# A change to a kernel

A Trainium2 kernel in raw Bass. Each change is traced through the code before it is run; then its result is given, and at the end why.

## The inputs

From the reference program:

~~~python
D_MODEL = 1024
BATCH = 1
SEQ = 512
DEPTH = 2
DEC_BATCH = 8
DEC_SEQ = 8
PAST_LEN = 2048
PAGE_SIZE = 128
N_A = DEPTH // 2
N_B = DEPTH - N_A
D_CONV = D_MODEL
CONV_W = 3
N_HEADS = 16
HEAD_DIM = D_MODEL // N_HEADS
D_ATTN = N_HEADS * HEAD_DIM
Q_BLOCK = 128
EPS = 1e-6
kernel_name = 'yoco_shortconv_forgetting_attn_step'
_drawn_inputs = setup_inputs
def setup_inputs(seed: int = 0) -> dict:
    key = jax.random.key(seed)
    ks = jax.random.split(key, 20)
    n_pages = PAST_LEN // PAGE_SIZE
    n_used = DEC_BATCH * n_pages
    n_pool = n_used + n_used // 4
    nrm = lambda k, shape, s=1.0: s * jax.random.normal(k, shape, jnp.float32)
    page_table = jax.random.permutation(ks[0], n_pool)[:n_used].reshape(DEC_BATCH, n_pages).astype(jnp.int32)
    return {
        'x_prompt': nrm(ks[1], (BATCH, SEQ, D_MODEL)),
        'x_sample': nrm(ks[2], (DEC_BATCH, DEC_SEQ, D_MODEL)),
        'state_conv': nrm(ks[3], (N_A, DEC_BATCH, CONV_W - 1, D_CONV)),
        'cache_k': nrm(ks[4], (n_pool, PAGE_SIZE, N_HEADS, HEAD_DIM)),
        'cache_v': nrm(ks[5], (n_pool, PAGE_SIZE, N_HEADS, HEAD_DIM)),
        'cache_logf': jax.nn.log_sigmoid(2.0 + nrm(ks[6], (n_pool, PAGE_SIZE, N_HEADS))),
        'page_table': page_table,
        'a_norm': 1.0 + nrm(ks[7], (N_A, D_MODEL), 0.02),
        'a_w_in': nrm(ks[8], (N_A, D_MODEL, 4 * D_CONV), D_MODEL ** -0.5),
        'a_conv': nrm(ks[9], (N_A, CONV_W, D_CONV), CONV_W ** -0.5),
        'a_w_out': nrm(ks[10], (N_A, D_CONV, D_MODEL), D_CONV ** -0.5),
        'kv_norm': 1.0 + nrm(ks[11], (D_MODEL,), 0.02),
        'kv_w': nrm(ks[12], (D_MODEL, 2 * D_ATTN + N_HEADS), D_MODEL ** -0.5),
        'kv_fbias': 2.0 + nrm(ks[13], (N_HEADS,), 0.1),
        'k_norm': 1.0 + nrm(ks[14], (HEAD_DIM,), 0.02),
        'b_norm': 1.0 + nrm(ks[15], (N_B, D_MODEL), 0.02),
        'b_w_in': nrm(ks[16], (N_B, D_MODEL, 2 * D_ATTN), D_MODEL ** -0.5),
        'q_norm': 1.0 + nrm(ks[17], (N_B, HEAD_DIM), 0.02),
        'b_w_out': nrm(ks[18], (N_B, D_ATTN, D_MODEL), D_ATTN ** -0.5),
    }
def setup_inputs(seed=0):
    import zlib
    import numpy as np
    out = dict(_drawn_inputs(seed))
    spreads = {}
    factors = {'kv_norm': 2.808, 'k_norm': 2.914, 'b_norm': 8.0, 'q_norm': 8.0}
    for name, (base, spread) in spreads.items():
        noise = np.random.default_rng([zlib.crc32(name.encode()), seed]).standard_normal(out[name].shape)
        drawn = base * np.exp(spread * noise) if base else spread * noise
        out[name] = __import__('jax').numpy.asarray(drawn.astype(out[name].dtype))
    for name, factor in factors.items():
        out[name] = (out[name] * factor).astype(out[name].dtype)
    return out
~~~

## The kernel

This version passes the check below. Parts that the changes do not touch are left out, as marked.

~~~python
from contextlib import ExitStack
import concourse.bass as bass
from concourse import mybir
F32 = mybir.dt.float32
F32R = mybir.dt.float32r
BF16 = mybir.dt.bfloat16
I32 = mybir.dt.int32
ALU = mybir.AluOpType
ACT = mybir.ActivationFunctionType
AX = mybir.AxisListType.X
P = 128
D = 1024
KT = D // P
SEQ = 512
NB = 8
NQ = 8
NS = NB * NQ
TOK = SEQ + NS
H = 16
HD = 64
CONV_W = 3
PAGE = 128
NPG = 16
PAST = NPG * PAGE
QB = SEQ // P
EPS = 1e-6
NT = 5
HALF = 256
TAIL = TOK - HALF
NEG = -1e30
RING = 8
STREAM = 2 * NPG
SLAB = 256
NSLAB = D // SLAB
C_ID, C_ONESB, C_TRI, C_CM, C_NM, C_QD, C_RST, C_ONE = 0, 128, 256, 384, 512, 1024, 1088, 1152
C_ALL = 1153
G_A, G_KV, G_B, G_CONV, G_K, G_Q = 0, 8, 16, 24, 48, 49
G_ALL = 50
def rows(t):
    return P if t < QB else NS
def toks(t):
    return slice(t * P, t * P + rows(t))
EARLY = ((0, 0), (0, 1), (0, 2), (0, 3), (1, 0), (1, 1), (1, 2), (0, 4), (1, 3), (1, 4))
class Chain:
    def __init__(self, eng, sem):
        self.eng, self.sem, self.base, self.n = eng, sem, 0, 0
    def link(self, ins):
        self.n += 1
        ins.then_inc(self.sem, 1)
        self.eng.wait_ge(self.sem, self.base + self.n)
    def loop(self, i, per, done):
        self.base, self.n, self.per = i * per + done, 0, per
    def end(self):
        assert self.n == self.per, (self.n, self.per)
def build(nc, ctx, x_prompt, x_sample, state_conv, cache_k, cache_v, cache_logf, page_table,
# ... lines 56 to 60 left out
    suffix_dram = nc.dram_tensor("suffix_scratch", [NB, H, PAST], F32, kind="Internal").ap()
    f_dram = nc.dram_tensor("f_scratch", [H, TOK], F32, kind="Internal").ap()
    h_dram = nc.dram_tensor("h_scratch", [NT * P, D], F32, kind="Internal").ap()
    at = {"top": nc.sbuf_base + (-nc.sbuf_base) % 32}
    def place(name, shape, dt=F32, over=None):
        n = 4 if dt is not BF16 else 2
        for s in shape[1:]:
            n *= s
        n += (-n) % 32
        off = at["top"] if over is None else over
        if over is None:
            at["top"] += n
        at[name] = off
        return nc.alloc_sbuf_tensor_at(name, shape, dt, offset=off)
    XH = place("xn_high", [P, KT, TOK], F32R)
    XL = place("xn_low", [P, KT, TOK], F32R)
    GH = place("gated_high", [P, KT, TOK], F32R)
    GL = place("gated_low", [P, KT, TOK], F32R)
    WH = place("w_high", [P, 2, KT, P], F32R)
    WL = place("w_low", [P, 2, KT, P], F32R)
    WR = place("w_raw", [P, 2, KT, P])
    ring = place("page_ring", [P, RING, D])
    KTS = [place("k_turned", [P, KT, 2 * PAGE])]
    PTS = place("p_turned", [P, NPG, P])
    KTS.append(place("k_turned_odd", [P, KT, 2 * PAGE], over=at["p_turned"]))
    SS = place("sample_scores", [P, PAST])
    SFX = place("suffix", [P, 2, 512])
    QZ = place("q_spread", [P, NB, KT, 32])
    CT = place("constants", [P, C_ALL])
    QT = place("q_t", [P, SEQ])
    KN_T = place("k_t", [P, TOK])
    VT = place("v_t", [P, TOK])
    SZ = place("silu_z", [P, TOK])
    SQ = place("squares", [P, TOK])
    RR = place("rsqrt", [P, TOK])
    KN = place("k_rows", [P, NT, P])
    VN = place("v_rows", [P, QB, P])
    FB = place("f_broad", [P, 2, SEQ])
    PB = [place("probs", [P, 2, SEQ]), place("probs_odd", [P, 2, SEQ - P], over=at["squares"])]
    PT = place("probs_t", [P, 2, QB, P])
    OPAST = place("o_past", [P, NB, 4 * HD])
    KS = place("ks_t", [P, KT, NS])
    VS = place("vs_rows", [NS, D])
    SZS = place("silu_zs", [P, KT, NS])
    GAIN = place("gains", [P, G_ALL])
    GQ = place("gain_q", [P, 1])
    IDB = place("ident_b", [P, P], BF16)
    CMB = place("causal_b", [P, P], BF16)
    CST = place("conv_tail", [P, KT, 18])
    ST = place("conv_state", [P, KT, 2 * NB])
    LFN = place("logf_rows", [P, NT, H])
    FQN = place("f_rows", [P, QB, H])
    CK = place("f_new", [P, NS])
    CQ = place("f_query", [P, NB])
    TINY = place("tiny", [P, 64])
    WFR = place("wf_raw", [P, KT, H], over=at["squares"])
    WFH = place("wf_high", [P, KT, H], F32R)
    WFL = place("wf_low", [P, KT, H], F32R)
    PTAB = place("page_row", [1, NB * NPG], I32)
    PIDX = place("page_column", [P, 1], I32)
    FBIAS = place("f_bias", [H, 1])
    QC = place("q_current", [P, KT, 32])
    MS = place("max_past", [P, NB])
    LS = place("sum_past", [P, NB])
    assert at["top"] <= nc.sbuf_usable_end, at["top"]
    X = place("residual", [P, NT, D], over=at["page_ring"])
    LF = place("logf_pages", [P, PAGE, H], over=at["page_ring"] + 5 * 4 * D)
    XS = place("x_scaled", [P, D], over=at["page_ring"] + 7 * 4 * D)
    CS = place("logf_sums", [P, H, PAGE], over=at["sample_scores"])
    STN = place("state_rows", [2 * NB, D], over=at["suffix"])
    GR = place("gain_rows", [G_ALL, P], over=at["f_broad"])
    JUNK = place("junk", [P, D], over=at["probs"])
    EXT = place("conv_in", [P, SEQ + 2], over=at["probs"])
    EXTS = place("conv_in_s", [P, NB, NQ + 2], over=at["probs"] + 4 * (SEQ + 8))
    CO = place("conv_rows", [18, D], over=at["probs_t"])
    WHB = place("w_high_b", [P, KT, SLAB], F32R, over=at["k_turned"])
    WLB = place("w_low_b", [P, KT, SLAB], F32R, over=at["p_turned"])
    WHA = WH[:, :, :, :].rearrange("p s k n -> p (s k n)").rearrange("p (k n) -> p k n", k=KT)
    WLA = WL[:, :, :, :].rearrange("p s k n -> p (s k n)").rearrange("p (k n) -> p k n", k=KT)
    WRA = WR[:, :, :, :].rearrange("p s k n -> p (s k n)").rearrange("p (k n) -> p k n", k=KT)
    first_q = [(WHB[:, :, s * P:(s + 1) * P], WLB[:, :, s * P:(s + 1) * P]) for s in range(2)]
    slab_h = [WHA, WHB[:, :, :]]
    slab_l = [WLA, WLB[:, :, :]]
    QF = place("queries", [P, KT, TOK], over=at["gated_high"])
    FA = place("f_raw", [H, TOK], over=at["k_t"])
    FN = place("f_neg", [H, TOK], over=at["v_t"])
    FE = place("f_exp", [H, TOK], over=at["silu_z"])
    FL = place("f_log", [H, TOK], over=at["probs"])
    FT = place("f_sum", [H, TOK], over=at["f_broad"])
    SN = place("new_scores", [P, NB, NS], over=at["suffix"])
    NBI = place("new_bias", [P, NB, NS], over=at["suffix"] + 4 * NB * NS)
    PNT = place("new_probs_t", [NS, NB, P], over=at["probs"])
    OM = place("o_merged", [P, NB, 4 * HD], over=at["sample_scores"])
    GS = place("gated_s", [P, KT, NS], over=at["probs_t"])
    ident = CT[:, C_ID:C_ID + P]
    PS = ctx.enter_context(nc.psum_tensor("psum", [P, 8, 512], F32))
    D0, D1, T0, T1, C0, C1, OP, OS = range(8)
    def sem(name):
        return ctx.enter_context(nc.semaphore(name))
# ... lines 160 to 164 left out
    s_gt, s_gain, s_stt, s_st = sem("gains_turned"), sem("gains_ready"), sem("state_turned"), sem("state_ready")
    s_bf = sem("bf16_consts")
    s_zero, s_rms = sem("q_spread_zero"), sem("rms_ready")
    s_xs, s_xt, s_xh, s_xl = sem("x_scaled"), sem("x_turned"), sem("xn_high_ready"), sem("xn_low_ready")
    a_raw = [sem(f"a_w_loaded{s}") for s in range(2)]
    a_scaled, a_high, a_split = sem("a_w_scaled"), sem("a_w_high"), sem("a_w_split")
    a_proj, a_c, a_v, a_z, a_cvz = sem("a_projected"), sem("a_c_out"), sem("a_v_made"), sem("a_silu"), sem("a_cvz")
    a_cv, a_g, a_gh, a_gl = sem("a_conv"), sem("a_gated"), sem("a_gated_high"), sem("a_gated_low")
    l_raw, l_scaled, l_high, l_split = sem("slab_loaded"), sem("slab_scaled"), sem("slab_high"), sem("slab_split")
    l_tile, l_evac = sem("out_tile"), sem("out_added")
# ... lines 175 to 187 left out
    b_c0, b_c0f, b_c1, b_c1f = sem("score0_full"), sem("score0_free"), sem("score1_full"), sem("score1_free")
# ... lines 189 to 204 left out
    LINKS = dict(dve_a=8, dve_b=10, act_b=2)
# ... lines 206 to 212 left out
    A_ORDER = (1, 2, 3, 0)
    def both(bank):
        return PS[:, bank:bank + 2, 0:HALF], PS[:, bank + 1, HALF:TAIL]
    def prompt2(ap):
        return ap.rearrange("p (a n) -> p a n", a=2)
    def gain(row):
        return GAIN[:, row:row + KT].unsqueeze(2).to_broadcast([P, KT, P])
# ... lines 220 to 233 left out
        def load_a(i, q):
            sp.dma_start(WR[:, q % 2, :, :], w_in[:, :, bass.ds((i + A_ORDER[q] * KT) * P, P)]).then_inc(a_raw[q % 2], 16)
        for q in range(2):
            load_a(0, q)
        def mixer(i, last):
            for q in range(4):
                if last and q >= 2:
                    continue
                sp.wait_ge(a_split, 4 * i + q + 1)
                load_a(i + q // 2, (q + 2) % 4)
# ... lines 244 to 246 left out
        def load_slab(w, col, n):
            sp.dma_start(WRA, w[:, :, bass.ds(col, SLAB)]).then_inc(l_raw, 16)
# ... lines 249 to 257 left out
        def load_suffix(b, c):
            src = suffix_dram[bass.ds(b, 1), :, c * 512:(c + 1) * 512].rearrange("a h n -> (a h) n")
            sp.dma_start(SFX[:, c % 2, :], src.unsqueeze(1).to_broadcast([H, NQ, 512])).then_inc(b_sfx[c % 2], 16)
        load_suffix(0, 0)
        load_suffix(0, 1)
        def load_w(w, col, slot):
            sp.dma_start(WR[:, slot, :, :], w[:, :, bass.ds(col, P)]).then_inc(b_raw[slot], 16)
# ... lines 265 to 275 left out
        def load_page(b, n):
            page = sp.value_load(PTAB[0:1, bass.ds(b * NPG + n % NPG, 1)], min_val=0, max_val=n_pool - 1)
            src = (kpages if n < NPG else vpages)[bass.ds(page, 1), :, :]
            sp.dma_start(ring[:, n % RING, :], src.rearrange("a p n -> (a p) n")).then_inc(b_page[n % RING], 16)
# ... lines 280 to 352 left out
    def _(pool):
# ... lines 354 to 362 left out
        def mixer(i, last):
            for q in range(4):
                if not (last and q >= 2):
                    pool.wait_ge(a_raw[q % 2], (2 * i + q // 2 + 2) * 16)
                    pool.tensor_tensor(WR[:, q % 2, :, :], WR[:, q % 2, :, :], gain(G_A),
                                       ALU.mult).then_inc(a_scaled, 1)
                if q == 2:
                    pool.wait_ge(a_z, i + 1)
                    pool.wait_ge(a_cv, i + 1)
                    pool.tensor_tensor(RR[:, :], RR[:, :], SZ[:, :], ALU.mult).then_inc(a_cvz, 1)
# ... lines 373 to 380 left out
        pool.tensor_tensor(WFR[:, :, :], WFR[:, :, :],
                           GAIN[:, G_KV:G_KV + KT].unsqueeze(2).to_broadcast([P, KT, H]), ALU.mult).then_inc(s_wfs, 1)
        def scale_b(slot, count, g):
            pool.wait_ge(b_raw[slot], 16 * count)
            pool.tensor_tensor(WR[:, slot, :, :], WR[:, slot, :, :], gain(g), ALU.mult).then_inc(b_scaled, 1)
        for n in range(10):
            scale_b(n % 2, n // 2 + 1, G_B if n < KT else G_KV)
# ... lines 388 to 390 left out
        def heads(i, last):
# ... lines 392 to 396 left out
            if not last:
                scale_b(1, 7 + 2 * i, G_KV)
                pool.wait_ge(b_c1, 8 * i + 4)
                pool.tensor_copy(QC[:, :, :].rearrange("p k n -> p (k n)"),
                                 QZ[:, bass.ds(i + 1, 1), :, :].rearrange("p a k n -> p (a k n)")).then_inc(b_qc, 1)
                pool.wait_ge(b_c0, 8 * i + 8)
                pool.wait_ge(b_c1, 8 * i + 8)
                pool.tensor_copy(QT[:, :], QF[:, bass.ds(i + 1, 1), 0:SEQ].rearrange("p a n -> p (a n)")).then_inc(b_qt, 1)
        with pool.Fori(0, NB - 1) as i:
# ... lines 406 to 408 left out
    def _(act):
        ch = Chain(act, s_ch_act)
        def norm(t, phase):
            n = NT * phase + t
            r = rows(t)
            if phase == 0:
                act.wait_ge(s_x[t], 16)
            else:
                act.wait_ge(l_evac, 5 * (NSLAB - 1) + t + 1)
            c = 6 * (t % 2)
            if n >= 2:
                act.wait_ge(s_xs, n - 1)
            ch.link(act.activation(JUNK[0:r, :], X[0:r, t, :], ACT.Square, accum_out=TINY[0:r, 4 + c:5 + c]))
            act.activation(TINY[0:r, 5 + c:6 + c], TINY[0:r, 4 + c:5 + c], ACT.Sqrt, bias=EPSB(r),
                           scale=1.0 / D).then_inc(s_rms, 1)
        def EPSB(r):
            return TINY[0:r, 3:4]
        def norm_high(t, phase):
            n = NT * phase + t
            b = 2 * (n % 3)
            act.wait_ge(s_xt, n + 1)
            src = PS[:, b:b + 2, :].rearrange("p a (k n) -> p (a k) n", k=4)[:, :, 0:rows(t)]
            act.activation(XH[:, :, toks(t)], src, ACT.Copy).then_inc(s_xh, 1)
        for r, v in ((G_K, k_norm), (G_Q, q_norm[0])):
            for e in range(2):
                act.dma_start(GR[r:r + 1, e * HD:(e + 1) * HD], v.unsqueeze(0)).then_inc(s_rows, 16)
        act.dma_start(STN[:, :], state_conv[0].rearrange("b s n -> (b s) n")).then_inc(s_rows, 16)
        act.dma_start(FBIAS[:, :], kv_fbias.unsqueeze(1)).then_inc(s_rows, 16)
        act.dma_start(PTAB[:, :], page_table.rearrange("b g -> (b g)").unsqueeze(0)).then_inc(s_rows, 16)
        act.wait_ge(s_bf, 3)
        norm(0, 0)
        for t in range(NT):
            if t + 1 < NT:
                norm(t + 1, 0)
            norm_high(t, 0)
        def high_a(n, slot):
            act.wait_ge(a_scaled, n + 1)
            act.activation(WH[:, slot, :, :], WR[:, slot, :, :], ACT.Copy).then_inc(a_high, 1)
        for q in range(2):
            high_a(q, q)
        def high_slab(s):
            act.activation(slab_h[s], WRA, ACT.Copy).then_inc(l_high, 1)
        def mixer(i, last):
            for q in range(4):
                act.wait_ge(a_proj, 4 * i + q + 1)
                if not (last and q >= 2):
                    high_a(4 * i + q + 2, q % 2)
                pr, sa = both(2 * q)
                if q == 0:
                    act.wait_ge(a_v, i)
                    act.activation(prompt2(SQ[:, 0:SEQ]), pr, ACT.Copy)
                    act.activation(SQ[:, SEQ:TOK], sa, ACT.Copy).then_inc(a_c, 1)
                if q == 2:
                    act.wait_ge(a_cvz, i)
                    act.activation(prompt2(SZ[:, 0:SEQ]), pr, ACT.Silu)
                    act.activation(SZ[:, SEQ:TOK], sa, ACT.Silu).then_inc(a_z, 1)
                    if last:
                        act.wait_ge(l_raw, 16)
                        high_slab(1)
                if q == 3:
                    act.wait_ge(a_g, i + 1)
                    act.activation(GH[:, bass.ds(i, 1), :].rearrange("p a n -> p (a n)"), VT[:, :],
                                   ACT.Copy).then_inc(a_gh, 1)
        with act.Fori(0, KT - 1) as i:
            mixer(i, False)
        mixer(KT - 1, True)
        for n in range(1, NSLAB):
# ... lines 476 to 479 left out
            if n == 1:
                act.wait_ge(s_wfs, 1)
                act.activation(WFH[:, :, :], WFR[:, :, :], ACT.Copy).then_inc(s_wfh, 1)
        def high_b(n, slot, to=None):
            act.wait_ge(b_scaled, n + 1)
            act.activation(to or WH[:, slot, :, :], WR[:, slot, :, :], ACT.Copy).then_inc(b_high, 1)
        act.wait_ge(l_tile, NT * (NSLAB - 1))
        high_b(0, 0, first_q[0][0])
        high_b(1, 1, first_q[1][0])
        for t in range(NT):
            norm(t, 1)
            if t:
                norm_high(t - 1, 1)
# ... lines 493 to 495 left out
        act.wait_ge(s_ctt, 1)
        act.activation(CO[:, :].rearrange("p (a n) -> p a n", a=2), PS[0:18, 6:8, :], ACT.Copy).then_inc(s_co, 1)
        act.wait_ge(s_fneg, 1)
        ch.link(act.activation(FE[:, :], FN[:, :], ACT.Exp))
        act.activation(FE[:, :], FE[:, :], ACT.Ln, bias=1.0).then_inc(s_fe, 1)
        def query(m, s):
# ... lines 502 to 509 left out
            act.activation(RR[:, 0:SEQ], PS[:, OP, :], ACT.Ln, bias=EPSB(P), scale=1.0 / HD)
            act.activation(RR[:, SEQ:TOK], PS[:, OS, 0:NS], ACT.Ln, bias=EPSB(P), scale=1.0 / HD).then_inc(q_ln, 1)
            act.wait_ge(q_ln, m + 1)
            act.activation(RR[:, :], RR[:, :], ACT.Exp, scale=-0.5).then_inc(q_rr, 1)
# ... lines 514 to 518 left out
        def heads(i, last):
            t0 = [0]
            def turned0(out, src):
                act.wait_ge(b_t0, 24 * i + t0[0] + 1)
                t0[0] += 1
                return act.activation(out, src, ACT.Copy)
            for k in range(NPG):
                c = (k % 2) * PAGE
                if k % 2 == 0 and k >= 4:
                    act.wait_ge((b_c0, b_c1)[k // 2 % 2], 8 * i + k // 4)
                turned0(KTS[k // 2 % 2][:, 0:4, c:c + PAGE],
                        PS[:, T0, :].rearrange("p (k n) -> p k n", k=4)).then_inc(b_t0f, 1)
# ... lines 531 to 571 left out
            def block_exp(r):
                w = (QB - r) * P
                c = 20 + 20 * (r % 2)
                act.wait_ge(b_nbp, 4 * i + r + 1)
                for e in range(2):
                    act.activation(PB[r % 2][:, e, 0:w], PB[r % 2][:, e, 0:w], ACT.Exp, bias=TINY[:, c + 4 + e:c + 5 + e],
                                   accum_out=TINY[:, c + 6 + e:c + 7 + e]).then_inc(b_ep, 1)
            def block_turned(r):
                w = (QB - r) * P
                turned0(PT[:, 0, 0:QB - r, :], PS[:, T0, 0:w].rearrange("p (k n) -> p k n", n=P)).then_inc(b_t0f, 1)
            def gate_log():
                pr, sa = both(D0)
                act.wait_ge(b_proj, KT + 3 * i + 3)
                act.wait_ge(b_gf, i)
                act.activation(prompt2(SZ[:, 0:SEQ]), pr, ACT.Abs)
                ch.link(act.activation(SZ[:, SEQ:TOK], sa, ACT.Abs))
                ch.link(act.activation(SZ[:, :], SZ[:, :], ACT.Exp, scale=-1.0))
                act.activation(SZ[:, :], SZ[:, :], ACT.Ln, bias=1.0).then_inc(b_zl, 1)
# ... lines 590 to 606 left out
            act.activation(OPAST[:, bass.ds(i, 1), :].rearrange("p a n -> p (a n)"), PS[:, OS, 0:4 * HD],
                           ACT.Copy).then_inc(b_sot, 1)
            act.wait_ge(b_gf, i + 1)
            act.activation(GH[:, bass.ds(i, 1), 0:SEQ].rearrange("p a n -> p (a n)"), SQ[:, 0:SEQ],
                           ACT.Copy).then_inc(b_gh, 1)
        with act.Fori(0, NB - 1) as i:
            heads(i, False)
        heads(NB - 1, True)
        act.wait_ge(l_raw, 16 * (NSLAB + 1))
        high_slab(0)
        act.wait_ge(m_exp, 1)
# ... lines 618 to 621 left out
        act.wait_ge(m_t, 1)
        act.activation(PNT[:, 0:4, :], PS[0:NS, T0, :].rearrange("p (k n) -> p k n", k=4), ACT.Copy).then_inc(m_ta, 1)
        act.wait_ge(l_raw, 16 * (NSLAB + 2))
        act.wait_ge(b_used, NPG * NB)
        high_slab(1)
        act.wait_ge(m_gs, 1)
        act.activation(GH[:, :, SEQ:TOK], GS[:, :, :], ACT.Copy).then_inc(m_gh, 1)
        for n in (2, 3):
            act.wait_ge(l_raw, 16 * (NSLAB + n + 1))
            act.wait_ge(l_tile, NT * NSLAB + 4 + 2 * n)
            high_slab(n % 2)
    @block.vector
    def _(dve):
        ch = Chain(dve, s_ch_dve)
        dve.memset(TINY[:, 3:4], EPS).then_inc(s_bf, 1)
        dve.wait_ge(s_const, 16)
        dve.tensor_copy(IDB[:, :], ident).then_inc(s_bf, 1)
        dve.tensor_copy(CMB[:, :], CT[:, C_CM:C_CM + P]).then_inc(s_bf, 1)
        dve.wait_ge(s_gt, 1)
        dve.tensor_copy(GAIN[:, :], PS[:, 6, 0:G_ALL]).then_inc(s_gain, 1)
        dve.wait_ge(s_gain, 1)
        dve.tensor_scalar(GQ[:, :], GAIN[:, G_Q:G_Q + 1], HD ** -0.5, None, ALU.mult)
        dve.wait_ge(s_stt, 1)
        dve.tensor_copy(ST[:, :, :], PS[:, 7, 128:256].rearrange("p (k n) -> p k n", k=KT)).then_inc(s_st, 1)
        def norm_scale(t, phase):
            n = NT * phase + t
            r = rows(t)
            c = 6 * (t % 2) + 4
            v, y, z = TINY[0:r, c:c + 1], TINY[0:r, c + 2:c + 3], TINY[0:r, c + 3:c + 4]
            dve.wait_ge(s_rms, n + 1)
            ch.link(dve.reciprocal(y, TINY[0:r, c + 1:c + 2]))
            ch.link(dve.tensor_scalar(v, v, 1.0 / D, EPS, ALU.mult, ALU.add))
            ch.link(dve.scalar_tensor_tensor(z, y, y, v, ALU.mult, ALU.mult))
            ch.link(dve.tensor_scalar(z, z, -0.5, 1.5, ALU.mult, ALU.add))
            if n:
                dve.wait_ge(s_xt, n)
            dve.tensor_scalar(XS[0:r, :], X[0:r, t, :], y, z, ALU.mult, ALU.mult).then_inc(s_xs, 1)
        def norm_low(t, phase):
            n = NT * phase + t
            b = 2 * (n % 3)
            dve.wait_ge(s_xh, n + 1)
            src = PS[:, b:b + 2, :].rearrange("p a (k n) -> p (a k) n", k=4)[:, :, 0:rows(t)]
            dve.tensor_tensor(XL[:, :, toks(t)], src, XH[:, :, toks(t)].bitcast(F32), ALU.subtract).then_inc(s_xl, 1)
        norm_scale(0, 0)
        for t in range(NT):
            if t + 1 < NT:
                norm_scale(t + 1, 0)
            norm_low(t, 0)
        def low_a(n, slot):
            dve.wait_ge(a_high, n + 1)
            dve.tensor_tensor(WL[:, slot, :, :], WR[:, slot, :, :], WH[:, slot, :, :].bitcast(F32),
                              ALU.subtract).then_inc(a_split, 1)
        for q in range(2):
            low_a(q, q)
        dve.wait_ge(s_lf, 16)
        one = CT[:, C_ONE:C_ONE + 1].to_broadcast([P, PAGE])
        for h in range(H):
# ... lines 679 to 681 left out
        def low_slab(n, s):
            dve.wait_ge(l_high, n + 1)
            dve.tensor_tensor(slab_l[s], WRA, slab_h[s].bitcast(F32), ALU.subtract).then_inc(l_split, 1)
        def mixer(i, last):
            ch.loop(i, LINKS["dve_a"], done)
            for q in range(4):
                if not (last and q >= 2):
                    low_a(4 * i + q + 2, q % 2)
                pr, sa = both(2 * q)
                if q == 1:
                    st = ST[:, bass.ds(i, 1), :].rearrange("p a (b s) -> p (a b) s", b=NB)
                    dve.tensor_copy(EXTS[:, :, 0:2], st)
                    dve.wait_ge(a_c, i + 1)
                    dve.wait_ge(a_proj, 4 * i + 2)
                    dve.tensor_tensor(prompt2(EXT[:, 2:SEQ + 2]), pr, prompt2(SQ[:, 0:SEQ]), ALU.mult)
                    dve.tensor_tensor(EXTS[:, :, 2:NQ + 2], sa.rearrange("p (b q) -> p b q", b=NB),
                                      SQ[:, SEQ:TOK].rearrange("p (b q) -> p b q", b=NB), ALU.mult).then_inc(a_v, 1)
                    dve.wait_ge(a_v, i + 1)
                    dve.wait_ge(a_g, i)
                    ch.link(dve.tensor_copy(CST[:, bass.ds(i, 1), 0:2].rearrange("p a n -> p (a n)"), EXT[:, SEQ:SEQ + 2]))
                    ch.link(dve.tensor_copy(
                        CST[:, bass.ds(i, 1), 2:18].rearrange("p a (b s) -> p (a b) s", b=NB), EXTS[:, :, NQ:NQ + 2]))
                    cvp = RR[:, 0:SEQ]
                    cvs = RR[:, SEQ:TOK].rearrange("p (b q) -> p b q", b=NB)
                    for j in range(CONV_W):
                        w = GAIN[:, bass.ds(G_CONV + j * KT + i, 1)]
                        if j == 0:
                            ch.link(dve.tensor_scalar(cvp, EXT[:, 0:SEQ], w, None, ALU.mult))
                            ch.link(dve.tensor_scalar(cvs, EXTS[:, :, 0:NQ], w, None, ALU.mult))
                        else:
                            ch.link(dve.scalar_tensor_tensor(cvp, EXT[:, j:j + SEQ], w, cvp, ALU.mult, ALU.add))
                            ins = dve.scalar_tensor_tensor(cvs, EXTS[:, :, j:j + NQ], w, cvs, ALU.mult, ALU.add)
                            if j == 1:
                                ch.link(ins)
                            else:
                                ins.then_inc(a_cv, 1)
                if q == 3:
                    if last:
                        low_slab(0, 1)
                    dve.wait_ge(a_proj, 4 * i + 4)
                    dve.wait_ge(a_cvz, i + 1)
                    ch.link(dve.tensor_tensor(prompt2(VT[:, 0:SEQ]), pr, prompt2(RR[:, 0:SEQ]), ALU.mult))
                    dve.tensor_tensor(VT[:, SEQ:TOK], sa, RR[:, SEQ:TOK], ALU.mult).then_inc(a_g, 1)
                    dve.wait_ge(a_gh, i + 1)
                    gl = GL[:, bass.ds(i, 1), :].rearrange("p a n -> p (a n)")
                    gh = GH[:, bass.ds(i, 1), :].rearrange("p a n -> p (a n)")
                    dve.tensor_tensor(gl, VT[:, :], gh.bitcast(F32), ALU.subtract).then_inc(a_gl, 1)
            ch.end()
        with dve.Fori(0, KT - 1) as i:
            mixer(i, False)
        mixer(KT - 1, True)
        ch.base, ch.n = 0, done + LINKS["dve_a"] * KT
        def out_tile(n, g, bank, t):
            dve.wait_ge(l_tile, n + 1)
            r = rows(t)
            x = X[0:r, t, bass.ds(g * SLAB, SLAB)]
            dve.tensor_tensor(x, PS[0:r, bank, 0:SLAB], x, ALU.add).then_inc(l_evac, 1)
        def low_b(n, slot, to=None):
            h, lo = to or (WH[:, slot, :, :], WL[:, slot, :, :])
            dve.wait_ge(b_high, n + 1)
            dve.tensor_tensor(lo, WR[:, slot, :, :], h.bitcast(F32), ALU.subtract).then_inc(b_split, 1)
        dve.wait_ge(s_rtot, 1)
        dve.tensor_tensor(CS[:, :, :], PS[:, 7, 0:H].unsqueeze(2).to_broadcast([P, H, PAGE]), CS[:, :, :],
                          ALU.subtract).then_inc(s_sfx, 1)
        low_slab(1, 0)
        dve.wait_ge(s_wfh, 1)
        dve.tensor_tensor(WFL[:, :, :], WFR[:, :, :], WFH[:, :, :].bitcast(F32), ALU.subtract).then_inc(s_wfl, 1)
        with dve.Fori(0, NSLAB // 2 - 1) as j:
            for s in range(2):
                for t in range(NT):
                    out_tile(5 * s + t + 10 * j, 2 * j + s, (5 * s + t) % 8, t)
                low_slab(2 * j + s + 2, 1 - s)
        for s in range(2):
            for t in range(NT):
                out_tile(5 * (NSLAB - 2 + s) + t, NSLAB - 2 + s, (5 * s + t) % 8, t)
            if s == 0:
                low_b(0, 0, first_q[0])
                low_b(1, 1, first_q[1])
        norm_scale(0, 1)
        for t in range(NT):
            if t + 1 < NT:
                norm_scale(t + 1, 1)
            norm_low(t, 1)
        dve.wait_ge(s_fp, 1)
        ch.link(dve.tensor_scalar(prompt2(FA[:, 0:SEQ]), PS[0:H, 2:4, 0:HALF], FBIAS[:, 0:1], None, ALU.add))
        ch.link(dve.tensor_scalar(FA[:, SEQ:TOK], PS[0:H, 3, HALF:TAIL], FBIAS[:, 0:1], None, ALU.add))
        ch.link(dve.tensor_scalar(FN[:, :], FA[:, :], -1.0, None, ALU.mult))
        dve.tensor_tensor(FN[:, :], FN[:, :], FA[:, :], ALU.min).then_inc(s_fneg, 1)
        dve.wait_ge(s_fe, 1)
        dve.scalar_tensor_tensor(FL[:, :], FA[:, :], 0.0, FE[:, :], ALU.min, ALU.subtract).then_inc(s_fl, 1)
        dve.wait_ge(s_fl, 1)
        dve.wait_ge(s_gt, 1)
        ch.link(dve.tensor_tensor_scan(FT[:, 0:SEQ], CT[0:H, C_ONE:C_ONE + 1].to_broadcast([H, SEQ]), FL[:, 0:SEQ],
                                       0.0, ALU.mult, ALU.add))
# ... lines 776 to 809 left out
            def turned1(out, src):
                dve.wait_ge(b_t1, 24 * i + t1[0] + 1)
                t1[0] += 1
                return dve.tensor_copy(out, src)
            def add_suffix(u):
                free, bank = ((b_c0f, C0), (b_c1f, C1))[u % 2]
                dve.tensor_tensor_reduce(
                    SS[:, u * 256:(u + 1) * 256], PS[:, bank, 0:256],
                    SFX[:, (u // 2) % 2, (u % 2) * 256:(u % 2) * 256 + 256],
                    1.0, NEG, ALU.add, ALU.max, TINY[:, 4 + u:5 + u]).then_inc(free, 1)
# ... lines 820 to 874 left out
            def block_divide(r):
                w = (QB - r) * P
                c = 20 + 20 * (r % 2)
                dve.wait_ge(b_ep, 8 * i + 2 * r + 2)
                ch.link(dve.reciprocal(TINY[:, c + 8:c + 10], TINY[:, c + 6:c + 8]))
                for e in range(2):
                    dve.tensor_scalar(PB[r % 2][:, e, 0:w], PB[r % 2][:, e, 0:w], TINY[:, c + 8 + e:c + 9 + e], None,
                                      ALU.mult).then_inc(b_pn, 1)
            def block_turned(r):
                w = (QB - r) * P
                turned1(PT[:, 1, 0:QB - r, :], PS[:, T1, 0:w].rearrange("p (k n) -> p k n", n=P)).then_inc(b_t1f, 1)
# ... lines 886 to 933 left out
        ch.link(dve.tensor_tensor(tn[:, 40:48], MS[:, :], tn[:, 4:12], ALU.subtract))
        dve.tensor_tensor(tn[:, 48:56], CQ[:, :], tn[:, 4:12], ALU.subtract).then_inc(m_exp, 1)
        dve.wait_ge(m_a, 1)
        ch.link(dve.tensor_tensor(LS[:, :], LS[:, :], tn[:, 40:48], ALU.mult))
# ... lines 938 to 941 left out
        def early_tile(n):
            out_tile(base + n, EARLY[n][0], n % 2, EARLY[n][1])
# ... lines 944 to 950 left out
        for b in range(NB):
            dve.wait_ge(m_pv, b // 2 + 1)
            ch.link(dve.scalar_tensor_tensor(OM[:, b, :], OPAST[:, b, :], tn[:, 40 + b:41 + b],
                                             PS[:, C0 + b // 2, (b % 2) * 256:(b % 2) * 256 + 256], ALU.mult, ALU.add))
            dve.tensor_scalar(OM[:, b, :], OM[:, b, :], LS[:, b:b + 1], None, ALU.mult).then_inc(m_om, 1)
        for n in (3, 4, 5):
            early_tile(n)
# ... lines 958 to 968 left out
        dve.wait_ge(m_gh, 1)
        dve.tensor_tensor(GL[:, :, SEQ:TOK], GS[:, :, :], GH[:, :, SEQ:TOK].bitcast(F32), ALU.subtract).then_inc(m_gl, 1)
        for n in range(6, 10):
            early_tile(n)
# ... lines 973 to 980 left out
    def _(pe):
        def turn(out, src, r=P):
            return pe.transpose(out, src, CT[0:r, C_ID:C_ID + r])
        pe.wait_ge(s_const, 16)
        pe.wait_ge(s_rows, 16 * 11)
        turn(PS[:, 6, 0:G_ALL], GR[:, :], G_ALL).then_inc(s_gt, 1)
        for k in range(KT):
            mm = turn(PS[:, 7, 128 + 16 * k:144 + 16 * k], STN[:, k * P:(k + 1) * P], 2 * NB)
        mm.then_inc(s_stt, 1)
        def norm_turn(t, phase):
            n = NT * phase + t
            b = 2 * (n % 3)
            pe.wait_ge(s_xs, n + 1)
            if n >= 3:
                pe.wait_ge(s_xl, n - 2)
            for k in range(KT):
                mm = turn(PS[:, b + k // 4, (k % 4) * P:(k % 4) * P + rows(t)], XS[0:rows(t), k * P:(k + 1) * P], rows(t))
            mm.then_inc(s_xt, 1)
        for t in range(NT):
            norm_turn(t, 0)
        def piece(slot, k, bank, weights=None):
            wh, wl = weights or (WH[:, slot, :, :], WL[:, slot, :, :])
            for n, (w, x) in enumerate(((wh, XH), (wh, XL), (wl, XH))):
                for h, c in enumerate((slice(0, HALF), slice(HALF, TOK))):
                    mm = pe.matmul(PS[:, bank + h, 0:c.stop - c.start], w[:, k, :], x[:, k, c],
                                   start=(k == 0 and n == 0), stop=(k == KT - 1 and n == 2))
            return mm
        pe.wait_ge(s_xl, NT)
        pe.wait_ge(s_st, 1)
        def mixer(i):
            for q in range(4):
                pe.wait_ge(a_split, 4 * i + q + 1)
                pe.wait_ge((a_c, a_v, a_z, a_g)[q], i)
                for k in range(KT):
                    mm = piece(q % 2, k, 2 * q)
                mm.then_inc(a_proj, 1)
# ... lines 1017 to 1021 left out
        pe.wait_ge(a_gl, KT)
        def out_tile(w, t, bank):
            r = rows(t)
            for k in range(KT):
                for p, (wp, x) in enumerate(((slab_h[w], GH), (slab_h[w], GL), (slab_l[w], GH))):
                    mm = pe.matmul(PS[0:r, bank, 0:SLAB], x[:, k, toks(t)], wp[:, k, :],
                                   start=(k == 0 and p == 0), stop=(k == KT - 1 and p == 2))
            mm.then_inc(l_tile, 1)
        def out_slab(g, s, n, w, first=False):
            pe.wait_ge(l_split, g + 1)
            for t in range(NT):
                if not first:
                    pe.wait_ge(l_evac, n + t - 1)
                out_tile(w, t, (5 * s + t) % 8)
        out_slab(0, 0, 0, 1, True)
        pe.wait_ge(s_sfx, 1)
        out_slab(1, 1, 5, 0)
        with pe.Fori(1, NSLAB // 2) as j:
            for s in range(2):
                out_slab(2 * j + s, s, 10 * j + 5 * s, 1 - s)
        pe.wait_ge(l_evac, 5 * NSLAB)
        for t in range(NT):
            norm_turn(t, 1)
        pe.wait_ge(s_xl, 2 * NT)
        for k in range(KT):
            mm = turn(PS[0:18, 6 + k // 4, (k % 4) * P:(k % 4 + 1) * P], CST[:, k, :])
# ... lines 1048 to 1055 left out
        def q_sum():
            pe.matmul(PS[:, OS, 0:NS], CT[:, C_ONESB:C_ONESB + P], SQ[:, SEQ:TOK], start=True, stop=True)
            pe.matmul(PS[:, OP, :], CT[:, C_ONESB:C_ONESB + P], SQ[:, 0:SEQ], start=True, stop=True).then_inc(q_ss, 1)
        def query(m, s, first=False):
            pe.wait_ge(b_split, m + 1)
            if not (first and m == 0):
                pe.wait_ge(q_out, m - 1)
            for k in range(KT):
                mm = piece(s, k, C0 * s, first_q[m] if first else None)
                if k == 2 and not (first and m == 0):
                    pe.wait_ge(q_sq, m)
                    pe.wait_ge(q_rr, m - 1)
                    q_sum()
            mm.then_inc(b_proj, 1)
# ... lines 1070 to 1087 left out
        def heads(i):
            t0, t1 = [0], [0]
            def free0():
                pe.wait_ge(b_t0f, 24 * i + t0[0])
                t0[0] += 1
            def free1():
                pe.wait_ge(b_t1f, 24 * i + t1[0])
                t1[0] += 1
# ... lines 1096 to 1108 left out
            def unit_scores(u):
                full, free, bank = ((b_c0, b_c0f, C0), (b_c1, b_c1f, C1))[u % 2]
                if u == 0:
                    pe.wait_ge(b_qc, i + 1)
                    pe.wait_ge(q_out, KT)
                pe.wait_ge(free, 8 * i + u // 2)
                pe.wait_ge(b_t0f, 24 * i + 2 * u + 2)
                pe.wait_ge(b_t1f, 24 * i + 2 * u + 2)
                for pp in range(2):
                    for j in range(4):
                        mm = pe.matmul(PS[32 * j:32 * j + 32, bank, 0:256], QC[:, 2 * j + pp, :],
                                       KTS[u % 2][:, 2 * j + pp, :],
                                       start=(pp == 0), stop=(pp == 1), tile_position=(0, 32 * j))
                mm.then_inc(full, 1)
            for k in range(NPG):
                pe.wait_ge(b_page[k % RING], (4 * i + k // RING + 1) * 16)
# ... lines 1125 to 1145 left out
            def block_scores(r):
                s = QB - 1 - r
                w = (s + 1) * P
                for e, (full, free, bank) in enumerate(((b_c0, b_c0f, C0), (b_c1, b_c1f, C1))):
                    pe.wait_ge(free, 8 * i + 4 + r)
                    pr = slice(64 * e, 64 * e + 64)
                    if s:
                        pe.matmul(PS[:, bank, 0:w - P], QT[pr, toks(s)], KN_T[pr, 0:w - P], start=True, stop=True)
                    pe.matmul(PS[:, bank, w - P:w], QT[pr, toks(s)], KN_T[pr, toks(s)], start=True, stop=False)
                    pe.matmul(PS[:, bank, w - P:w], IDB[:, :], CMB[:, :], start=False, stop=True).then_inc(full, 1)
            def block_turn(r):
                for e in range(2):
                    pe.wait_ge(b_pn, 8 * i + 2 * r + e + 1)
                    (free0, free1)[e]()
                    for kb in range(QB - r):
                        mm = turn(PS[:, T0 + e, kb * P:(kb + 1) * P], PB[r % 2][:, e, kb * P:(kb + 1) * P])
                    mm.then_inc((b_t0, b_t1)[e], 1)
            def block_out(r):
                s = QB - 1 - r
                pe.wait_ge(b_t0f, 24 * i + 21 + r)
                pe.wait_ge(b_t1f, 24 * i + 21 + r)
                for kb in range(s + 1):
                    for e in range(2):
                        mm = pe.matmul(PS[64 * e:64 * e + 64, OP, toks(s)], VN[:, kb, 64 * e:64 * e + 64],
                                       PT[:, e, kb, :], start=(kb == 0), stop=(kb == s))
                if r == QB - 1:
                    mm.then_inc(b_po, 1)
# ... lines 1173 to 1176 left out
            for src in (KN_T, VT):
# ... lines 1178 to 1181 left out
                mm.then_inc(b_t0, 1)
                turn(PS[0:NS, T1, 0:P], src[:, SEQ:TOK]).then_inc(b_t1, 1)
                if src is KN_T:
                    project(2, [2])
# ... lines 1186 to 1231 left out
        def early_tile(n):
            if n in (0, 4):
                pe.wait_ge(l_split, NSLAB + n // 4 + 1)
            if n == 7:
                pe.wait_ge(m_gl, 1)
            if n >= 2:
                pe.wait_ge(l_evac, NT * NSLAB + n - 1)
            out_tile(*EARLY[n], n % 2)
# ... lines 1240 to 1271 left out
_INS = ['x_prompt', 'x_sample', 'state_conv', 'cache_k', 'cache_v', 'cache_logf', 'page_table',
        'a_norm', 'a_w_in', 'a_conv', 'a_w_out', 'kv_norm', 'kv_w', 'kv_fbias', 'k_norm',
        'b_norm', 'b_w_in', 'q_norm', 'b_w_out']
_OUTS = [('y_prompt', (1, SEQ, D)), ('y_sample', (NB, NQ, D)), ('conv_prompt', (1, 1, CONV_W - 1, D)),
# ... lines 1276 to 1295 left out
def kernel(**inputs):
# ... lines 1297 to 1304 left out
    for name, a in given.items():
        arrays[f"in_{name}"] = a
        args[name] = nc.dram_tensor(f"in_{name}", a.shape, _mybir.dt.from_np(a.dtype), kind="ExternalInput").ap()
    for name, shape in _OUTS:
        args[name] = nc.dram_tensor(f"out_{name}", shape, _mybir.dt.float32, kind="ExternalOutput").ap()
# ... lines 1310 to 1314 left out
~~~

## The check

Each version is built for the chip and then run in the instruction-level simulator with its race detector on. The run must end, and the outputs must be finite and agree with the reference within bounds. A version can fail by a data race, a semaphore race, a deadlock, NaN or inf, wrong values, a read of memory that it has not written, or a refusal by the build. The simulator fills memory that was never written with NaN and refuses most reads of bytes that still belong to an earlier tile.

## Change 1, to the kernel above

~~~diff
--- before.py
+++ after.py
@@ -40,6 +40,8 @@
     return P if t < QB else NS
 def toks(t):
     return slice(t * P, t * P + rows(t))
+NORM_BANKS = (0, 2, 4, 0, 2) + (2, 4, 2, 4, 6)
+NORM_BANKS_FREE = {3: 1, 4: 2, 7: 6, 8: 7}
 EARLY = ((0, 0), (0, 1), (0, 2), (0, 3), (1, 0), (1, 1), (1, 2), (0, 4), (1, 3), (1, 4))
 class Chain:
     def __init__(self, eng, sem):
@@ -125,7 +127,7 @@
     assert at["top"] <= nc.sbuf_usable_end, at["top"]
     X = place("residual", [P, NT, D], over=at["page_ring"])
     LF = place("logf_pages", [P, PAGE, H], over=at["page_ring"] + 5 * 4 * D)
-    XS = place("x_scaled", [P, D], over=at["page_ring"] + 7 * 4 * D)
+    XS = [place("x_scaled", [P, D], over=at["page_ring"] + 7 * 4 * D), place("x_scaled_odd", [P, D], over=at["o_past"])]
     CS = place("logf_sums", [P, H, PAGE], over=at["sample_scores"])
     STN = place("state_rows", [2 * NB, D], over=at["suffix"])
     GR = place("gain_rows", [G_ALL, P], over=at["f_broad"])
@@ -425,7 +427,7 @@
             return TINY[0:r, 3:4]
         def norm_high(t, phase):
             n = NT * phase + t
-            b = 2 * (n % 3)
+            b = NORM_BANKS[n]
             act.wait_ge(s_xt, n + 1)
             src = PS[:, b:b + 2, :].rearrange("p a (k n) -> p (a k) n", k=4)[:, :, 0:rows(t)]
             act.activation(XH[:, :, toks(t)], src, ACT.Copy).then_inc(s_xh, 1)
@@ -435,17 +437,19 @@
         act.dma_start(STN[:, :], state_conv[0].rearrange("b s n -> (b s) n")).then_inc(s_rows, 16)
         act.dma_start(FBIAS[:, :], kv_fbias.unsqueeze(1)).then_inc(s_rows, 16)
         act.dma_start(PTAB[:, :], page_table.rearrange("b g -> (b g)").unsqueeze(0)).then_inc(s_rows, 16)
+        act.preload_act_table_set("sqrt_and_friends")
         act.wait_ge(s_bf, 3)
+        def high_a(n, slot):
+            act.wait_ge(a_scaled, n + 1)
+            act.activation(WH[:, slot, :, :], WR[:, slot, :, :], ACT.Copy).then_inc(a_high, 1)
         norm(0, 0)
         for t in range(NT):
             if t + 1 < NT:
                 norm(t + 1, 0)
             norm_high(t, 0)
-        def high_a(n, slot):
-            act.wait_ge(a_scaled, n + 1)
-            act.activation(WH[:, slot, :, :], WR[:, slot, :, :], ACT.Copy).then_inc(a_high, 1)
-        for q in range(2):
-            high_a(q, q)
+            if t == 2:
+                high_a(0, 0)
+        high_a(1, 1)
         def high_slab(s):
             act.activation(slab_h[s], WRA, ACT.Copy).then_inc(l_high, 1)
         def mixer(i, last):
@@ -486,6 +490,7 @@
         act.wait_ge(l_tile, NT * (NSLAB - 1))
         high_b(0, 0, first_q[0][0])
         high_b(1, 1, first_q[1][0])
+        act.preload_act_table_set("sqrt_and_friends")
         for t in range(NT):
             norm(t, 1)
             if t:
@@ -653,26 +658,27 @@
             ch.link(dve.tensor_scalar(v, v, 1.0 / D, EPS, ALU.mult, ALU.add))
             ch.link(dve.scalar_tensor_tensor(z, y, y, v, ALU.mult, ALU.mult))
             ch.link(dve.tensor_scalar(z, z, -0.5, 1.5, ALU.mult, ALU.add))
-            if n:
-                dve.wait_ge(s_xt, n)
-            dve.tensor_scalar(XS[0:r, :], X[0:r, t, :], y, z, ALU.mult, ALU.mult).then_inc(s_xs, 1)
+            if n >= 2:
+                dve.wait_ge(s_xt, n - 1)
+            dve.tensor_scalar(XS[n % 2][0:r, :], X[0:r, t, :], y, z, ALU.mult, ALU.mult).then_inc(s_xs, 1)
         def norm_low(t, phase):
             n = NT * phase + t
-            b = 2 * (n % 3)
+            b = NORM_BANKS[n]
             dve.wait_ge(s_xh, n + 1)
             src = PS[:, b:b + 2, :].rearrange("p a (k n) -> p (a k) n", k=4)[:, :, 0:rows(t)]
             dve.tensor_tensor(XL[:, :, toks(t)], src, XH[:, :, toks(t)].bitcast(F32), ALU.subtract).then_inc(s_xl, 1)
         norm_scale(0, 0)
+        def low_a(n, slot):
+            dve.wait_ge(a_high, n + 1)
+            dve.tensor_tensor(WL[:, slot, :, :], WR[:, slot, :, :], WH[:, slot, :, :].bitcast(F32),
+                              ALU.subtract).then_inc(a_split, 1)
         for t in range(NT):
             if t + 1 < NT:
                 norm_scale(t + 1, 0)
             norm_low(t, 0)
-        def low_a(n, slot):
-            dve.wait_ge(a_high, n + 1)
-            dve.tensor_tensor(WL[:, slot, :, :], WR[:, slot, :, :], WH[:, slot, :, :].bitcast(F32),
-                              ALU.subtract).then_inc(a_split, 1)
-        for q in range(2):
-            low_a(q, q)
+            if t == 3:
+                low_a(0, 0)
+        low_a(1, 1)
         dve.wait_ge(s_lf, 16)
         one = CT[:, C_ONE:C_ONE + 1].to_broadcast([P, PAGE])
         for h in range(H):
@@ -751,17 +757,17 @@
                 for t in range(NT):
                     out_tile(5 * s + t + 10 * j, 2 * j + s, (5 * s + t) % 8, t)
                 low_slab(2 * j + s + 2, 1 - s)
-        for s in range(2):
-            for t in range(NT):
-                out_tile(5 * (NSLAB - 2 + s) + t, NSLAB - 2 + s, (5 * s + t) % 8, t)
-            if s == 0:
-                low_b(0, 0, first_q[0])
-                low_b(1, 1, first_q[1])
-        norm_scale(0, 1)
         for t in range(NT):
-            if t + 1 < NT:
-                norm_scale(t + 1, 1)
-            norm_low(t, 1)
+            out_tile(5 * (NSLAB - 2) + t, NSLAB - 2, t, t)
+        low_b(0, 0, first_q[0])
+        low_b(1, 1, first_q[1])
+        for t in range(NT + 3):
+            if t < NT:
+                out_tile(5 * (NSLAB - 1) + t, NSLAB - 1, (5 + t) % 8, t)
+            if t >= 3:
+                norm_low(t - 3, 1)
+            if 1 <= t <= NT:
+                norm_scale(t - 1, 1)
         dve.wait_ge(s_fp, 1)
         ch.link(dve.tensor_scalar(prompt2(FA[:, 0:SEQ]), PS[0:H, 2:4, 0:HALF], FBIAS[:, 0:1], None, ALU.add))
         ch.link(dve.tensor_scalar(FA[:, SEQ:TOK], PS[0:H, 3, HALF:TAIL], FBIAS[:, 0:1], None, ALU.add))
@@ -982,21 +988,22 @@
         def turn(out, src, r=P):
             return pe.transpose(out, src, CT[0:r, C_ID:C_ID + r])
         pe.wait_ge(s_const, 16)
+        def norm_turn(t, phase):
+            n = NT * phase + t
+            b = NORM_BANKS[n]
+            pe.wait_ge(s_xs, n + 1)
+            if n in NORM_BANKS_FREE:
+                pe.wait_ge(s_xl, NORM_BANKS_FREE[n])
+            for k in range(KT):
+                mm = turn(PS[:, b + k // 4, (k % 4) * P:(k % 4) * P + rows(t)], XS[n % 2][0:rows(t), k * P:(k + 1) * P], rows(t))
+            mm.then_inc(s_xt, 1)
+        norm_turn(0, 0)
         pe.wait_ge(s_rows, 16 * 11)
         turn(PS[:, 6, 0:G_ALL], GR[:, :], G_ALL).then_inc(s_gt, 1)
         for k in range(KT):
             mm = turn(PS[:, 7, 128 + 16 * k:144 + 16 * k], STN[:, k * P:(k + 1) * P], 2 * NB)
         mm.then_inc(s_stt, 1)
-        def norm_turn(t, phase):
-            n = NT * phase + t
-            b = 2 * (n % 3)
-            pe.wait_ge(s_xs, n + 1)
-            if n >= 3:
-                pe.wait_ge(s_xl, n - 2)
-            for k in range(KT):
-                mm = turn(PS[:, b + k // 4, (k % 4) * P:(k % 4) * P + rows(t)], XS[0:rows(t), k * P:(k + 1) * P], rows(t))
-            mm.then_inc(s_xt, 1)
-        for t in range(NT):
+        for t in range(1, NT):
             norm_turn(t, 0)
         def piece(slot, k, bank, weights=None):
             wh, wl = weights or (WH[:, slot, :, :], WL[:, slot, :, :])
@@ -1036,11 +1043,14 @@
         out_slab(0, 0, 0, 1, True)
         pe.wait_ge(s_sfx, 1)
         out_slab(1, 1, 5, 0)
-        with pe.Fori(1, NSLAB // 2) as j:
-            for s in range(2):
-                out_slab(2 * j + s, s, 10 * j + 5 * s, 1 - s)
-        pe.wait_ge(l_evac, 5 * NSLAB)
+        out_slab(2, 0, 10, 1)
+        pe.wait_ge(l_split, NSLAB)
         for t in range(NT):
+            pe.wait_ge(l_evac, 15 + t - 1)
+            out_tile(0, t, (5 + t) % 8)
+            if t >= 2:
+                norm_turn(t - 2, 1)
+        for t in range(3, NT):
             norm_turn(t, 1)
         pe.wait_ge(s_xl, 2 * NT)
         for k in range(KT):
@@ -1146,12 +1156,15 @@
             def block_scores(r):
                 s = QB - 1 - r
                 w = (s + 1) * P
-                for e, (full, free, bank) in enumerate(((b_c0, b_c0f, C0), (b_c1, b_c1f, C1))):
-                    pe.wait_ge(free, 8 * i + 4 + r)
-                    pr = slice(64 * e, 64 * e + 64)
-                    if s:
+                pe.wait_ge(b_c0f, 8 * i + 4 + r)
+                pe.wait_ge(b_c1f, 8 * i + 4 + r)
+                heads2 = ((slice(0, 64), C0, b_c0), (slice(64, 128), C1, b_c1))
+                if s:
+                    for pr, bank, full in heads2:
                         pe.matmul(PS[:, bank, 0:w - P], QT[pr, toks(s)], KN_T[pr, 0:w - P], start=True, stop=True)
+                for pr, bank, full in heads2:
                     pe.matmul(PS[:, bank, w - P:w], QT[pr, toks(s)], KN_T[pr, toks(s)], start=True, stop=False)
+                for pr, bank, full in heads2:
                     pe.matmul(PS[:, bank, w - P:w], IDB[:, :], CMB[:, :], start=False, stop=True).then_inc(full, 1)
             def block_turn(r):
                 for e in range(2):
~~~

### Trace

1. The hunks, in order.
- Module level: `NORM_BANKS` (banks for n = 0..9) and `NORM_BANKS_FREE` (`s_xl` thresholds).
- `XS` becomes two buffers, the odd one over `o_past`.
- ACT `norm_high`: bank from the table.
- ACT: `preload_act_table_set` twice; `high_a(0, 0)` moves to after `norm_high(2, 0)`.
- DVE `norm_scale`: `s_xt` wait relaxed to n-1, `XS[n % 2]`. `norm_low`: bank from the table. `low_a(0, 0)` moves after `norm_low(3, 0)`.
- DVE: the last slab's evacuation is interleaved with the phase 1 norm.
- PE: `norm_turn` is defined earlier, and `norm_turn(0, 0)` is issued before the `s_rows` wait and the gain turn.
- PE: `Fori(1, NSLAB // 2)` is unrolled, phase 1 turns are interleaved, and `l_evac >= 5 * NSLAB` goes.
- PE `block_scores`: both free waits come first, and matmuls alternate between C0 and C1.

2. `XS[1]` at `o_past`: P x 1024 floats is 4096 bytes per partition; `OPAST` holds 8 * 256 * 4 = 8192. No other printed `place` uses that offset, and `OPAST` is first written in `heads`. Writes to `XS[n % 2]` need the turn of n-2 done: `s_xt >= n - 1` says exactly that. At n = 5, odd, it requires `s_xt >= 4`, covering n = 3. Closed by `dve.wait_ge(s_xt, n - 1)`.

3. Phase 0 banks: 0-1, 2-3, 4-5, 0-1, 2-3. n = 3 waits `s_xl >= 1`, the evacuation of n = 0; n = 4 waits `s_xl >= 2`. The gain and state turns use banks 6 and 7. No overlap.

4. Does the moved `norm_turn(0, 0)` still get its input? On PE the order is now
`pe.wait_ge(s_const, 16)`, then inside `norm_turn`, `pe.wait_ge(s_xs, n + 1)` with n = 0, that is `s_xs >= 1`. Only afterwards come `pe.wait_ge(s_rows, 16 * 11)` and
`turn(PS[:, 6, 0:G_ALL], GR[:, :], G_ALL).then_inc(s_gt, 1)`, followed by the state turns with `mm.then_inc(s_stt, 1)`.
So `s_gt` and `s_stt` stay 0 until `s_xs` reaches 1.

5. Who raises `s_xs`? `dve.tensor_scalar(XS[n % 2][0:r, :], ...).then_inc(s_xs, 1)` in `norm_scale`, first called as `norm_scale(0, 0)`. The DVE stream in front of that call is printed without a gap:
`dve.memset(TINY[:, 3:4], EPS)`, `dve.wait_ge(s_const, 16)`, two copies for `s_bf`, then `dve.wait_ge(s_gt, 1)`, the `GAIN` copy, `dve.wait_ge(s_gain, 1)`, the `GQ` scaling, `dve.wait_ge(s_stt, 1)`, the `ST` copy, then the definitions and `norm_scale(0, 0)`.
No hunk alters those setup lines; the DVE hunk begins inside `norm_scale`. The function definitions issue nothing.

6. By hand: `s_const` reaches 16. `s_bf` becomes 3. ACT passes `act.wait_ge(s_bf, 3)`, runs `norm(0, 0)`, and `s_rms` becomes 1. DVE stands at `s_gt >= 1` with `s_gt` = 0. PE stands at `s_xs >= 1` with `s_xs` = 0. Each engine has its own instruction stream, as the Trainium skill's "The Big Picture" page says, and PE's reordering concerns only weight loads pulled ahead of in-flight matmuls. Neither engine can step past its own wait.

7. Could another increment free either one? The printed increment of `s_gt` is PE's gain turn and that of `s_xs` is DVE's scaling. Lines 160 to 164, which declare semaphores, and gaps in other blocks are left out, but the uses fit one producer each: `s_xs` is compared with n + 1 over ten scalings. The PE prefix is likewise printed without a gap in the diff. The cycle is closed and holds on every schedule.

8. ACT: would it break the cycle? ACT goes on to `norm(1, 0)`, which has no `s_xs` wait since n = 1. Then `norm_high(0, 0)` waits `s_xt >= 1`, which PE has not raised. ACT joins the stall.

9. Phase 1 for completeness. Slab 3 tiles are 15 to 19 in banks 5, 6, 7, 0, 1, waiting `l_evac >= 14 + t`. n = 5 uses banks 2-3 after `l_evac >= 16`, so tiles 12 and 13 are out. n = 6 uses 4-5; tiles 14 and 15 are out by 17. n = 7 reuses 2-3 after `s_xl >= 6`; n = 8 reuses 4-5 after `s_xl >= 7`. n = 9 uses 6-7; `s_xs >= 10` comes after DVE has evacuated every tile. The bank order holds.

10. Does the phase 1 interleave itself stall? DVE t = 1 runs `norm_scale(0, 1)`; ACT needs `l_evac >= 16`, given at t = 0. PE's n = 5 turn follows tile 17 and needs `s_xs >= 6`, given at t = 1. DVE t = 3 needs tile 18, which PE issues after that turn, then `s_xh >= 6`, for which ACT first does `norm(1, 1)` at `l_evac >= 17`. At t = 4, tile 19 needs the n = 6 turn and `s_xs >= 7`, given at t = 2. At t = 5, `norm_low(2, 1)` needs the n = 7 turn with `s_xl >= 6`, given at t = 3. No cycle there. For the PE work behind the phase 1 turns, the removed `l_evac >= 20` wait is covered by `pe.wait_ge(s_xl, 2 * NT)`, since DVE raises it to 10 only after evacuating all tiles; the turns themselves rest on the waits of step 9.

11. The moved weight split: `high_a(0, 0)` waits `a_scaled >= 1` and precedes `low_a(0, 0)`, which waits `a_high >= 1`. Pool's setup scaling of slot 0 is in left-out lines. If it reads `GAIN` it depends on `s_gain`, behind the same stall.

12. `block_scores`: C0 and C1 are separate banks, each with start and stop groups in the former order, and both free waits precede the writes. The full increments stay on the final matmul of each bank. No fault in the printed lines.

13. `preload_act_table_set("sqrt_and_friends")` is a builder call whose legality the Trainium skill does not say; its set list has `sqrt_and_others`. No verdict rests on it.

14. Ranking: the circular wait of steps 4 to 7 is met in the prologue, on every schedule, before any output. PE waits for `s_xs` from DVE while DVE waits for `s_gt` from PE. The forecast is a deadlock; the only rival is a refusal of the preload call at build.

Verdict before the run: it deadlocks (chance of passing: 3 in 100).

### Result

The version deadlocked.

~~~text
DeadlockException: Deadlock detected!
simulate(): machine quiescent with 53 timeline(s) still parked — deadlock:
  core 0 I-1587: parked on SemWait { wait: SyncWait { sync_type: semaphore, id: 117, ant_name: Some("gains_ready"), wait_mode: sem_ge_imm, wait_value: Some(1), wait_reg: None }, receive_overhead_ns: 8 }
  core 0 I-1740: parked on SemWait { wait: SyncWait { sync_type: semaphore, id: 124, ant_name: Some("x_turned"), wait_mode: sem_ge_imm, wait_value: Some(1), wait_reg: None }, receive_overhead_ns: 8 }
  core 0 I-2304: parked on SemWait { wait: SyncWait { sync_type: semaphore, id: 116, ant_name: Some("gains_turned"), wait_mode: sem_ge_imm, wait_value: Some(1), wait_reg: None }, receive_overhead_ns: 7 }
[cut]
~~~

## Trying a fix

Steps 4 to 8 found it: gains_turned at 1 is DVE's s_gt wait, x_turned at 1 is ACT's s_xt wait, and gains_ready at 1 is likely Pool, in left-out lines. The cut message shows no s_xs line. The first scaling must precede DVE's s_gt wait.

~~~diff
--- before.py
+++ after.py
@@ -643,10 +643,4 @@
         dve.tensor_copy(IDB[:, :], ident).then_inc(s_bf, 1)
         dve.tensor_copy(CMB[:, :], CT[:, C_CM:C_CM + P]).then_inc(s_bf, 1)
-        dve.wait_ge(s_gt, 1)
-        dve.tensor_copy(GAIN[:, :], PS[:, 6, 0:G_ALL]).then_inc(s_gain, 1)
-        dve.wait_ge(s_gain, 1)
-        dve.tensor_scalar(GQ[:, :], GAIN[:, G_Q:G_Q + 1], HD ** -0.5, None, ALU.mult)
-        dve.wait_ge(s_stt, 1)
-        dve.tensor_copy(ST[:, :, :], PS[:, 7, 128:256].rearrange("p (k n) -> p k n", k=KT)).then_inc(s_st, 1)
         def norm_scale(t, phase):
             n = NT * phase + t
@@ -669,4 +663,10 @@
             dve.tensor_tensor(XL[:, :, toks(t)], src, XH[:, :, toks(t)].bitcast(F32), ALU.subtract).then_inc(s_xl, 1)
         norm_scale(0, 0)
+        dve.wait_ge(s_gt, 1)
+        dve.tensor_copy(GAIN[:, :], PS[:, 6, 0:G_ALL]).then_inc(s_gain, 1)
+        dve.wait_ge(s_gain, 1)
+        dve.tensor_scalar(GQ[:, :], GAIN[:, G_Q:G_Q + 1], HD ** -0.5, None, ALU.mult)
+        dve.wait_ge(s_stt, 1)
+        dve.tensor_copy(ST[:, :, :], PS[:, 7, 128:256].rearrange("p (k n) -> p k n", k=KT)).then_inc(s_st, 1)
         def low_a(n, slot):
             dve.wait_ge(a_high, n + 1)
~~~

DVE's first scaling now needs only `s_rms`, which ACT raises after `s_bf` reaches 3, so PE's early turn completes and the gain and state turns follow. The four chain links keep their order and total, and banks 6 and 7 stay apart from banks 0 to 5. The phase 1 banks and waits check out. What remains is a left-out tile over `o_past`, or a left-out prologue wait, that the stall concealed. Chance of passing: 86 in 100.

The patched version passed the check.

The run confirms that the stall is gone and that nothing it hid fails this check; the patched version was not run on a chip. The patch cures the fault: every wait of the change stays. It gives up the early `GAIN` copy, which now follows the first scaling. PE's turn could instead go back behind the gain and state turns, which drops that part of the change. That Pool owns the "gains_ready" wait is a guess at left-out lines.

## Why change 1 failed

Two in-order streams hang when each waits for an increment that the other issues only behind its own wait. In the version before the change, PE turned the gains and the state rows before any `norm_turn`, which protected the same DVE lines.

A chip would hang too (not run). The skill's architecture page gives each engine its own instruction stream. The rule of the cycle itself comes from the code.

The trace in hindsight. The forecast was right. Steps 4 to 6 decided it, and they hold.

Step 2's first write of `OPAST` and step 11's Pool scaling rest partly on left-out lines. The wait on "gains_ready" fits step 11 but does not name Pool. Step 13's doubt about `preload_act_table_set` is settled for this builder, since the failing version reached the simulator and the patched version passed with the call kept. The pass also agrees with steps 9, 10 and 12 under the simulator, though no run tested those hunks alone.

To carry over. When a block with a wait is moved ahead of other work on one engine, find the engine that raises that semaphore and check that nothing before its increment waits, directly or through another engine, for the work just moved behind.
